# A change to a kernel

A Trainium2 kernel in raw Bass for eight cores. Each change is traced through the code before it is run; then its result is given, and at the end why.

## The inputs

From the reference program:

~~~python
D_MODEL = 2048
BATCH = 1
SEQ = 256
DEPTH = 1
MLA_HEADS = 8
MLA_NOPE = 128
MLA_ROPE = 64
MLA_QK = MLA_NOPE + MLA_ROPE
MLA_V = 128
MLA_Q_RANK = 768
MLA_KV_RANK = 512
MLA_WIDTH = MLA_HEADS * MLA_V
ROPE_THETA = 10000.0
Q_BLOCK = 128
MOBA_HEADS = 8
MOBA_HEAD_DIM = 128
MOBA_WIDTH = MOBA_HEADS * MOBA_HEAD_DIM
MOBA_BLOCK = 256
MOBA_TOPK = 3
MOBA_Q_CHUNK = 16
MIX_WIDTH = MLA_WIDTH + MOBA_WIDTH
IN_SPLITS = [MLA_Q_RANK, MLA_KV_RANK, MLA_ROPE, MOBA_WIDTH, MOBA_WIDTH, MOBA_WIDTH]
IN_COLS = sum(IN_SPLITS)
PEER_HEADS = 8
PEER_NKEYS = 128
PEER_EXPERTS = PEER_NKEYS * PEER_NKEYS
PEER_DKEY = 256
PEER_TOPK = 16
PEER_TOKEN_CHUNK = 128
EPS = 1e-6
NEG = -1e30
kernel_name = 'hymba_mla_moba_peer_layer'
_drawn_inputs = setup_inputs
def setup_inputs(seed: int = 0) -> dict:
    key = jax.random.key(seed)
    ks = jax.random.split(key, 22)
    L = DEPTH
    def nrm(k, shape, scale):
        return jax.random.normal(k, shape, jnp.float32) * scale
    def gain(k, shape):
        return 1.0 + 0.02 * jax.random.normal(k, shape, jnp.float32)
    return {
        'x': nrm(ks[0], (BATCH, SEQ, D_MODEL), 1.0),
        'c': nrm(ks[1], (BATCH, D_MODEL), 1.0),
        'w_ada': nrm(ks[2], (L, D_MODEL, 6 * D_MODEL), 0.5 * D_MODEL ** -0.5),
        'b_ada': nrm(ks[3], (L, 6 * D_MODEL), 0.01),
        'g_pre_mix': gain(ks[4], (L, D_MODEL)),
        'w_in': nrm(ks[5], (L, D_MODEL, IN_COLS), D_MODEL ** -0.5),
        'g_q_lat': gain(ks[6], (L, MLA_Q_RANK)),
        'w_uq': nrm(ks[7], (L, MLA_Q_RANK, MLA_HEADS * MLA_QK), MLA_Q_RANK ** -0.5),
        'g_kv_lat': gain(ks[8], (L, MLA_KV_RANK)),
        'w_ukv': nrm(ks[9], (L, MLA_KV_RANK, MLA_HEADS * (MLA_NOPE + MLA_V)), MLA_KV_RANK ** -0.5),
        'g_out_mla': gain(ks[10], (L, MLA_WIDTH)),
        'g_out_moba': gain(ks[11], (L, MOBA_WIDTH)),
        'w_out': nrm(ks[12], (L, MIX_WIDTH, D_MODEL), MIX_WIDTH ** -0.5),
        'g_post_mix': gain(ks[13], (L, D_MODEL)),
        'g_pre_ffn': gain(ks[14], (L, D_MODEL)),
        'w_peer_q': nrm(ks[15], (L, D_MODEL, PEER_HEADS * PEER_DKEY), D_MODEL ** -0.5),
        'sub_keys_1': nrm(ks[16], (L, PEER_HEADS, PEER_NKEYS, PEER_DKEY // 2), (PEER_DKEY // 2) ** -0.5),
        'sub_keys_2': nrm(ks[17], (L, PEER_HEADS, PEER_NKEYS, PEER_DKEY // 2), (PEER_DKEY // 2) ** -0.5),
        'u_experts': nrm(ks[18], (L, PEER_EXPERTS, D_MODEL), D_MODEL ** -0.5),
        'v_experts': nrm(ks[19], (L, PEER_EXPERTS, D_MODEL), (PEER_HEADS * PEER_TOPK) ** -0.5),
        'g_post_ffn': gain(ks[20], (L, D_MODEL)),
    }
def setup_inputs(seed=0):
    import zlib
    import numpy as np
    out = dict(_drawn_inputs(seed))
    spreads = {}
    factors = {'g_q_lat': 4.474, 'g_post_ffn': 8.0}
    for name, (base, spread) in spreads.items():
        noise = np.random.default_rng([zlib.crc32(name.encode()), seed]).standard_normal(out[name].shape)
        drawn = base * np.exp(spread * noise) if base else spread * noise
        out[name] = __import__('jax').numpy.asarray(drawn.astype(out[name].dtype))
    for name, factor in factors.items():
        out[name] = (out[name] * factor).astype(out[name].dtype)
    return out
~~~

## The kernel

This version passes the check below. Parts that the changes do not touch are left out, as marked.

~~~python
from contextlib import ExitStack
import numpy as np
import concourse.bass as bass
from concourse import mybir
CORES = 8
P = 128
D = 2048
T = 256
OWN = T // CORES
KD = D // P
QR, KVR, ROPE, HD, MH = 768, 512, 64, 128, 8
KQ, KKV = QR // P, KVR // P
HW = MH * HD
NK, PH, PK = 128, 8, 16
EXPERTS = NK * NK
HS = P // OWN
LISTS = 2 * PH // HS
HR = PH // HS
CB = 512
CC = CB // P
EPS = 1e-6
BIG = -1e30
WRING = 4
RING = 4
SLOT = 2 * D
ROWS = 8
QUARTERS = 4
QC = KD // QUARTERS
QW = 2 * QC * P
QT = KD // 4
WT = KD // 2
G_GATE1, G_SHIFT2, G_SCALE2 = QUARTERS, QUARTERS + 1, QUARTERS + 2
ADA_TILES = QUARTERS * QT + 3 * WT
ADA_AT = (28, 34, 36, 38)
G2_RING = 1
MULTI = 5
MULTI_AT = (0, 1, 8, 15, 22)
OUTSIDE = float(2 ** 20)
AHEAD = 2
# ... lines 40 to 42 left out
ACT = mybir.ActivationFunctionType
ALU = mybir.AluOpType
AX = mybir.AxisListType.X
C_ID, C_ROT, C_SUM, C_IOTA = 0, 128, 192, 320
C_SLOPE = 336
C_REL = C_SLOPE + 8
C_LOADED = C_REL + T
C_BIAS = (C_LOADED, C_LOADED + T, C_REL)
C_COS, C_SIN = C_LOADED + 2 * T, C_LOADED + 4 * T
C_PICK = C_SIN + 2 * T
R_GATE1, R_OM, R_SHIFT2, R_SCALE2, R_PF, R_GATE2, R_OF, R_ALL = range(8)
C_ALL = C_PICK + R_ALL * OWN
V_C, V_B, V_PM, V_Q, V_KV, V_ATT, V_ALL = 0, 16, 48, 64, 70, 74, 90
STREAM = (("p1", KD // 2, 2 * (KVR + ROPE + HW)), ("p2", KD, 2 * HW + QR), ("uq", KQ // 2, 2 * MH * (HD + ROPE)),
          ("uk", 1, MH * KVR), ("uv", 1, KKV * HW), ("out", KD // 2, SLOT), ("pq", KD // 2, SLOT),
          ("sub", 1, 2 * PH * NK), ("gate2", KD // 2 - G2_RING, SLOT))
FIRST, END, TILES = {}, {}, []
# ... lines 60 to 62 left out
    END[_name] = len(TILES)
HALVES = ((slice(0, P // 2), slice(P // 2, P)), (slice(P // 2, P), slice(0, P // 2)))
# ... lines 65 to 71 left out
def v_row(n):
    q = n % ROWS
    return 2 * ((END["gate2"] - WRING + q // 2) % WRING) + q % 2
def ada_group(n):
    if n < QUARTERS * QT:
        return n // QT, n % QT, KD // QT, QW
    g, i = divmod(n - QUARTERS * QT, WT)
    return QUARTERS + g, i, KD // WT, D
def ada_done(n):
    g, i, rows, _ = ada_group(n)
    return KD * g + rows * (i + 1)
def places(core):
    return (core * OWN + np.arange(T)) % T
def turns(core):
    half = ROPE // 2
    inv = (np.float32(10000.0) ** (-np.arange(half, dtype=np.float32) / np.float32(half))).astype(np.float32)
    ang = (places(core).astype(np.float32)[:, None] * inv[None, :]).astype(np.float32)
    return np.ascontiguousarray(np.stack([np.tile(f(ang).T.astype(np.float32), (2, 1)) for f in (np.cos, np.sin)], 1))
def tables(core):
# ... lines 91 to 96 left out
    t[:, C_SUM:C_SUM + P] = np.tile(np.eye(OWN, dtype=np.float32), (HS, HS))
# ... lines 98 to 103 left out
    t[:, C_REL:C_REL + T] = np.tile((places(core)[None, :] - q).astype(np.float32), (HS, 1))
    return t
def build(nc, args, out):
    base = -(-nc.sbuf_base // 64) * 64
    def at(name, off, shape, dt=F32):
        return nc.alloc_sbuf_tensor_at(name, shape, dt, offset=base + off)
# ... lines 110 to 127 left out
    stage = at("stage", z + 16384, [P, CB])
    t1 = at("t1", z, [P, CB])
    h2 = at("h2", z + 2048, [P, CB])
# ... lines 131 to 168 left out
    om = at("om", z + 13312, [P, CB])
    pf = at("pf", z + 15360, [P, CB])
    sc2 = at("sc2", z + 17408, [P, CB])
# ... lines 172 to 181 left out
    x1 = at("x1", z + 3456, [P, CB])
    oT = at("oT", z + 5504, [P, 2 * MH, OWN])
# ... lines 184 to 198 left out
    q_ss, o_ss, y_ss, n_ss, f_ss = (small[:, a:b] for a, b in ((80, 81), (82, 84), (84, 85), (85, 86), (86, 87)))
    q_r, o_r, y_r, n_r, f_r = (small[:, a:b] for a, b in ((88, 89), (90, 92), (92, 93), (93, 94), (94, 95)))
    S_Q, S_O, S_Y, S_N, S_F = 128, 130, 132, 133, 134
    rkv = rx[:, 0:T]
# ... lines 203 to 218 left out
    with ExitStack() as ctx:
        ps = ctx.enter_context(nc.psum_tensor("ps", [P, 8, 512], F32))
        def sem(name):
            return ctx.enter_context(nc.semaphore(name))
# ... lines 223 to 227 left out
        v_full = [sem(f"v_full{q}") for q in range(ROWS)]
        w_used, ada_used, ones_ok, c_exp, c_ok = map(sem, ("w_used", "ada_used", "ones_ok", "c_exp", "c_ok"))
        x_sq, x_mm, x_aff, x_root, xr_ok, h_ok = map(sem, ("x_sq", "x_mm", "x_aff", "x_root", "xr_ok", "h_ok"))
        mod_mm, mod_ok, gate1_ev, gate1_mm = map(sem, ("mod_mm", "mod_ok", "gate1_ev", "gate1_mm"))
        p1_ev, kv_sq, kv_mm, kv_aff, kv_root, kv_ok = map(sem, ("p1_ev", "kv_sq", "kv_mm", "kv_aff", "kv_root", "kv_ok"))
        q_sq, q_ev, q_mm, q_aff, q_root, q_ok, mv_ev = map(sem, ("q_sq", "q_ev", "q_mm", "q_aff", "q_root", "q_ok", "mv_ev"))
# ... lines 234 to 238 left out
        ol_mm, ol_ev, o_sq, o_mm, o_aff, o_root, o_nrm, ot_mm, o_ok, sel_ok, csb_ok = map(sem, (
            "ol_mm", "ol_ev", "o_sq", "o_mm", "o_aff", "o_root", "o_nrm", "ot_mm", "o_ok", "sel_ok", "csb_ok"))
        wide_mm, wide_ev = sem("wide_mm"), sem("wide_ev")
        y_sq, y_mm, y_aff, y_root, x1_ok = map(sem, ("y_sq", "y_mm", "y_aff", "y_root", "x1_ok"))
        n_sq, n_mm, n_aff, n_root = map(sem, ("n_sq", "n_mm", "n_aff", "n_root"))
        h2_ok, h2t_mm, h2t_ev, hb_part, hb_rest = map(sem, ("h2_ok", "h2t_mm", "h2t_ev", "hb_part", "hb_rest"))
        pq_ev, pqt_mm, pqt_ev, key_ev, r_peak, r_exp, idx_ok = map(sem, (
            "pq_ev", "pqt_mm", "pqt_ev", "key_ev", "r_peak", "r_exp", "idx_ok"))
# ... lines 247 to 257 left out
        def w_tile(m):
            return wring[:, m % WRING, :]
        turn = cst[0:ROPE, C_COS:C_COS + 4 * T].rearrange("p (f s t) -> p f s t", f=2, s=2)
        def flat(tile):
            return tile.rearrange("p a b -> p (a b)")
        def per_chunk(cols, n=KD, t=OWN):
            return cols.unsqueeze(2).to_broadcast([P, n, t])
        def per_token(row, n=KD, t=OWN):
            return row.unsqueeze(1).to_broadcast([P, n, t])
        def block_rows(j):
            return slice(j * OWN, (j + 1) * OWN)
        @block.sync
        def _(sp):
# ... lines 271 to 274 left out
            for m, (name, i, width) in enumerate(TILES):
                if m >= WRING:
                    sp.wait_ge(w_used, m - WRING + 1)
                i += G2_RING if name == "gate2" else 0
                sp.dma_start(w_tile(m)[:, 0:width], args[f"w_{name}"][i]).then_inc(w_full[m % WRING], 16)
# ... lines 280 to 285 left out
        def _(pool):
# ... lines 287 to 291 left out
            def gather(table, n, own, multi, row, full):
                kind, i = UNITS[n]
                index = own[:, i:i + 1] if kind == "own" else multi[:, i:i + 1]
                pool.indirect_dma_start(row, None, args[table], bass.IndirectOffsetOnAxis(ap=index, axis=0),
                                        bounds_check=EXPERTS - 1, oob_is_err=False).then_inc(full, 16)
            def gather_u(n):
                if n >= ROWS:
                    kind, i = UNITS[n - ROWS]
                    if kind == "own":
                        pool.wait_ge(u_dot, 2 * (i + 1))
                    else:
                        pool.wait_ge(tr_mm, CC * (i + 1))
                gather("u_experts", n, idx, idx_m, u_rows[:, n % ROWS, :], u_full[n % ROWS])
            def gather_v(n):
                if n >= ROWS:
                    pool.wait_ge(v_mm, n - ROWS + 1)
                elif n < ROWS - 2:
                    pool.wait_ge(w_used, END["gate2"] - WRING + n // 2 + 1)
                else:
                    pool.wait_ge(g2_mm, 1)
                gather("v_experts", n, idx_v, idx_mv, v_rows[:, v_row(n), :], v_full[n % ROWS])
# ... lines 313 to 326 left out
        def _(pe):
            mm = nc.tensor.matmul
            def w_wait(m):
                pe.wait_ge(w_full[m % WRING], 16 * (m // WRING + 1))
            def mod_sum(g):
                pe.wait_ge(ada_used, KD * (g + 1))
                for m in range(2 * QC):
                    c0 = 2 * QC * g + m
                    last = mm(ps[:, 7, c0:c0 + 1], acc[:, g % 2, m * P:(m + 1) * P], ones[:, 0:1], start=True, stop=True)
                last.then_inc(mod_mm, 1)
            pe.wait_ge(ones_ok, 1)
            pe.wait_ge(x_sq, 1)
# ... lines 339 to 343 left out
            for c in range(CC):
                last = nc.tensor.transpose(ps[:, 1, c * P:(c + 1) * P], stage[:, c * P:(c + 1) * P], ident)
            last.then_inc(own_mm, 1)
            pe.wait_ge(x_aff, 1)
            pe.wait_ge(own_ev, 1)
            for k in range(KD):
# ... lines 350 to 364 left out
                if k % 2:
                    last.then_inc(w_used, 1)
            for k in range(KD):
                m = FIRST["p2"] + k
# ... lines 369 to 377 left out
                for j in range(HS):
                    n = min(CB, HW + QR - j * CB)
                    last = mm(ps[block_rows(j), 4, 0:n], hT[:, k, 0:OWN], w_tile(m)[:, HW + j * CB:HW + j * CB + n],
                              start=k == 0, stop=k == KD - 1)
                last.then_inc(w_used, 1)
                if k == KD // 2:
                    pe.wait_ge(kv_sq, 1)
# ... lines 385 to 387 left out
                if k == KD // 2 + 2:
                    pe.wait_ge(p1_ev, 7)
                    pe.wait_ge(ada_used, KD * (G_GATE1 + 1))
                    for j in range(HS):
                        last = mm(ps[block_rows(j), 6, :], ones[:, 0:OWN], acc[:, G_GATE1 % 2, j * CB:(j + 1) * CB],
                                  start=True, stop=True)
                    last.then_inc(mod_mm, 1)
            def token_sum(col, n, parts, ready, done):
                pe.wait_ge(ready, 1)
                mm(ps[0:n, 7, col:col + parts.shape[1]], same[0:n, 0:n], parts[0:n], start=True, stop=True).then_inc(done, 1)
            def feature_major(bank, src, done, n=P):
                for c in range(CC):
                    last = nc.tensor.transpose(ps[:, bank, c * P:c * P + n], src[0:n, c * P:(c + 1) * P], ident[0:n, 0:n])
                last.then_inc(done, 1)
            token_sum(S_Q, 3 * OWN, q_ss, q_sq, q_mm)
            pe.wait_ge(q_ev, 1)
            pe.wait_ge(p1_ev, 7)
            for c in range(2):
                last = nc.tensor.transpose(ps[:, 5, c * P:(c + 1) * P], stage[:, c * P:(c + 1) * P], ident)
            last.then_inc(mq_mm, 1)
            pe.wait_ge(kv_ok, 1)
# ... lines 409 to 421 left out
            for c in (2, 3):
                last = nc.tensor.transpose(ps[:, 5, c * P:c * P + 3 * OWN], stage[0:3 * OWN, c * P:(c + 1) * P],
                                           ident[0:3 * OWN, 0:3 * OWN])
            last.then_inc(ql_mm, 1)
            pe.wait_ge(ql_ev, 1)
            for k in range(KQ):
# ... lines 428 to 434 left out
                if k % 2:
                    last.then_inc(w_used, 1)
            pe.wait_ge(uq_tm_ev, 1)
            r0 = 2 * OWN
# ... lines 439 to 449 left out
            for h in range(MH):
                g, j = h // HS, h % HS
                last = mm(ps[block_rows(j), g, :], qn[:, h % CC, h // CC, :], w_tile(m)[:, h * KVR:(h + 1) * KVR],
                          start=True, stop=True)
            last.then_inc(w_used, 1)
            def probs_t(g0):
                for b in range(2):
                    for g in (g0, g0 + 1):
                        last = nc.tensor.transpose(ps[:, 5 + b, g * P:(g + 1) * P], sc[:, g, b * P:(b + 1) * P], ident)
                last.then_inc(pt_mm, 1)
# ... lines 460 to 464 left out
                for g in range(2):
                    c0 = (b % 2) * T + g * P
                    last = nc.tensor.transpose(ps[:, 2 + b // 2, c0:c0 + P], qa_tm[:, g, b * P:(b + 1) * P], ident)
            last.then_inc(qt_mm, 1)
            pe.wait_ge(qa_ev, 2)
            pe.wait_ge(rope_ok, 1)
            for g in range(2):
                for b in range(KKV):
                    mm(ps[:, 4, g * T:(g + 1) * T], qa[:, b, g * P:(g + 1) * P], kvT[:, b, :], start=b == 0, stop=False)
                last = mm(ps[:, 4, g * T:(g + 1) * T], rp[:, g * P:(g + 1) * P], rp[:, T:2 * T], start=False, stop=True)
            last.then_inc(s_mm, 1)
            pe.wait_ge(pt_ev, 1)
            for g in range(2):
                for b in range(2):
                    for j in range(HS):
                        h = g * HS + j
                        mm(ps[block_rows(j), 2, (2 + g) * P:(3 + g) * P], probT[:, b, 2 * P + h * OWN:2 * P + (h + 1) * OWN],
                           mv[:, b, h * HD:(h + 1) * HD], start=b == 0, stop=b == 1)
            pe.wait_ge(s_prob, 2)
            probs_t(0)
            pe.wait_ge(pt_ev, 2)
            for b in range(KKV):
                for t in range(2):
                    last = mm(ps[:, b // 2, (b % 2) * T:(b % 2 + 1) * T], kvtok[:, t, b * P:(b + 1) * P], probT[:, t, 0:T],
                              start=t == 0, stop=t == 1)
            last.then_inc(ol_mm, 1)
            pe.wait_ge(ol_ev, 2)
            m = FIRST["uv"]
            w_wait(m)
            for g in range(2):
                for b in range(KKV):
                    for j in range(HS):
                        h = g * HS + j
                        last = mm(ps[block_rows(j), 2, g * P:(g + 1) * P], ola[:, b, h * OWN:(h + 1) * OWN],
                                  w_tile(m)[:, b * HW + h * HD:b * HW + (h + 1) * HD], start=b == 0, stop=b == KKV - 1)
            last.then_inc(w_used, 1)
            token_sum(S_O, P, o_ss, o_sq, o_mm)
            pe.wait_ge(o_nrm, 1)
            feature_major(3, stage, ot_mm)
            def own_product(name, bank, chunk):
                for k in range(KD):
                    m = FIRST[name] + k // 2
                    if k % 2 == 0:
                        w_wait(m)
                    for j in range(HS):
                        c0 = (k % 2) * D + j * CB
                        last = mm(ps[block_rows(j), bank, :], chunk(k), w_tile(m)[:, c0:c0 + CB],
                                  start=k == 0, stop=k == KD - 1)
                    if k % 2:
                        last.then_inc(w_used, 1)
            def repeated(bank, r, start=True, stop=True):
                for j in range(HS):
                    last = mm(ps[block_rows(j), bank, :], cst[0:R_ALL, C_PICK + r * OWN:C_PICK + (r + 1) * OWN],
                              wide[:, j * CB:(j + 1) * CB], start=start, stop=stop)
                return last
            def mod_wide(g, bank, r):
                pe.wait_ge(ada_used, KD * (g + 1))
                for j in range(HS):
                    mm(ps[block_rows(j), bank, :], ones[:, 0:OWN], acc[:, g % 2, j * CB:(j + 1) * CB], start=True, stop=False)
                repeated(bank, r, start=False).then_inc(mod_mm, 1)
            pe.wait_ge(ld_wide, 16)
            repeated(0, R_GATE1, stop=False)
            pe.wait_ge(gate1_ev, 1)
            for j in range(HS):
                last = mm(ps[block_rows(j), 0, :], ident[:, j * OWN:(j + 1) * OWN], gg2[:, :], start=False, stop=True)
            last.then_inc(gate1_mm, 1)
            pe.wait_ge(o_ok, 1)
            own_product("out", 4, lambda k: oT[:, k, :])
            for bank, r in ((5, R_OM), (6, R_PF), (3, R_OF)):
                repeated(bank, r).then_inc(wide_mm, 1)
            token_sum(S_Y, P, y_ss, y_sq, y_mm)
            mod_wide(G_SHIFT2, 1, R_SHIFT2)
            token_sum(S_N, P, n_ss, n_sq, n_mm)
            mod_wide(G_SCALE2, 2, R_SCALE2)
            pe.wait_ge(wide_ev, 3)
            pe.wait_ge(h2_ok, 1)
            feature_major(3, h2, h2t_mm)
            pe.wait_ge(h2t_ev, 1)
            own_product("pq", 4, lambda k: h2T[:, k % CC, k // CC, :])
            pe.wait_ge(pq_ev, 1)
            feature_major(5, stage, pqt_mm)
            pe.wait_ge(pqt_ev, 1)
            m = FIRST["sub"]
            w_wait(m)
            for c in range(CC):
                for j in range(HS):
                    n = j * LISTS + c
                    last = mm(ps[block_rows(j), 1, c * NK:(c + 1) * NK], pqT[:, c, j, :], w_tile(m)[:, n * NK:(n + 1) * NK],
                              start=True, stop=True)
            last.then_inc(w_used, 1)
            def gate2(lo, hi):
                for i in range(lo, hi):
                    n, m = ADA_TILES + i, FIRST["gate2"] + i - G2_RING
                    if i < G2_RING:
                        pe.wait_ge(ada_full[n % RING], 16 * (n // RING + 1))
                        w = ring[:, n % RING, :]
                    else:
                        w_wait(m)
                        w = w_tile(m)
                    for k in (2 * i, 2 * i + 1):
                        for j in range(HS):
                            c0 = (k % 2) * D + j * CB
                            last = mm(ps[block_rows(j), 7, :], csb[:, k, :], w[:, c0:c0 + CB], start=False, stop=k == KD - 1)
                    last.then_inc(gate_used if i < G2_RING else g2_mm if i == KD // 2 - 1 else w_used, 1)
            pe.wait_ge(csb_ok, 1)
            repeated(7, R_GATE2, stop=False)
            gate2(0, 4)
            pe.wait_ge(tabs_ok, 1)
            for t in range(OWN):
                g = t // 4
                pe.wait_ge(oh_ok, 2 * t + 2)
                if t % 4 == 0 and g >= 2:
                    pe.wait_ge(oht_ev, g - 1)
# ... lines 578 to 598 left out
            def broadcast(t):
                for hf in range(2):
                    if t >= 1:
                        pe.wait_ge(u_dot, 2 * (t - 1) + hf + 1)
                    for n in range(2):
                        c0 = hf * (D // 2) + n * CB
                        last = mm(ps[:, 1 + 2 * hf + n, :], sel[:, t, :], hbw[:, c0:c0 + CB], start=True, stop=True)
                    last.then_inc(bc_mm, 1)
# ... lines 607 to 620 left out
            def shared_sum(s):
                pe.wait_ge(pd_ev, s + 1)
                mm(ps[:, 7, P + s * OWN:P + (s + 1) * OWN], dot_p[:, :], same[:, 0:OWN], start=True, stop=True).then_inc(md_mm, 1)
# ... lines 624 to 628 left out
            def first_half(n):
                kind, i = UNITS[n]
                if kind == "own":
                    broadcast(i)
                else:
                    shared_dots(n, i)
                    shared_sum(i)
# ... lines 636 to 652 left out
        def _(act):
            fn = nc.scalar.activation
            chain = [0]
            def link(ins):
                chain[0] += 1
                ins.then_inc(act_chain, 1)
                act.wait_ge(act_chain, chain[0])
            act.wait_ge(ld_vec, 16)
            fn(cs, vec[:, V_C:V_C + KD], ACT.Exp, scale=-1.0).then_inc(c_exp, 1)
            act.wait_ge(ld_x, 16)
            fn(flat(sqx[:, :, :]), flat(hT[:, :, :]), ACT.Square).then_inc(x_sq, 1)
            fn(stage[:, :].rearrange("p (c j t) -> p c j t", c=CC, j=HS),
               hT[:, :, 0:OWN].rearrange("p (j c) t -> p c j t", c=CC), ACT.Copy).then_inc(own_in, 1)
            act.wait_ge(x_aff, 1)
            fn(rx[:, :], rx[:, :], ACT.Sqrt).then_inc(x_root, 1)
            act.wait_ge(own_mm, 1)
            fn(x1[:, :], ps[:, 1, :], ACT.Copy).then_inc(own_ev, 1)
            act.wait_ge(xr_ok, 1)
            for k in range(KD):
# ... lines 672 to 675 left out
                fn(hT[:, k, :], hT[:, k, :], ACT.Identity, bias=mod[:, c0:c0 + 1],
                   scale=sc1[:, k:k + 1]).then_inc(h_ok, 1)
            act.wait_ge(w_used, END["p1"])
            for b in range(2):
                fn(flat(kvT[:, 2 * b:2 * b + 2, :]), ps[:, b, :], ACT.Copy).then_inc(p1_ev, 1)
# ... lines 681 to 683 left out
            act.wait_ge(p1_ev, 2)
            fn(flat(kvsq[:, :, :]), flat(kvT[:, :, :]), ACT.Square).then_inc(kv_sq, 1)
            act.wait_ge(mod_mm, G_GATE1 + 1)
            fn(gg2[:, :], ps[:, 6, :], ACT.Copy).then_inc(gate1_ev, 1)
            act.wait_ge(kv_aff, 1)
            fn(rkv, rkv, ACT.Sqrt).then_inc(kv_root, 1)
            act.wait_ge(w_used, END["p2"])
            fn(stage[0:3 * OWN, 2 * P:CB], ps[0:3 * OWN, 4, 2 * P:CB], ACT.Square, accum_out=q_ss[0:3 * OWN]).then_inc(q_sq, 1)
            fn(stage[:, 0:2 * P], ps[:, 4, 0:2 * P], ACT.Copy).then_inc(q_ev, 1)
            act.wait_ge(q_aff, 1)
            fn(q_r[0:3 * OWN], q_r[0:3 * OWN], ACT.Sqrt).then_inc(q_root, 1)
            act.wait_ge(mq_mm, 1)
            fn(qT[:, 0:2, :, :].rearrange("p c j t -> p (c j t)"), ps[:, 5, 0:2 * P], ACT.Copy).then_inc(mq_ev, 1)
            for n in range(4):
                fn(mv[:, n // 2, (n % 2) * 512:(n % 2 + 1) * 512], ps[:, n, :], ACT.Copy).then_inc(mv_ev, 1)
            def exps(n, g0):
                act.wait_ge(s_peak, n)
                for g in (g0, g0 + 1):
                    last = fn(sc[:, g, :], sc[:, g, :], ACT.Exp, bias=npeak[:, g:g + 1], accum_out=esum[:, g:g + 1])
                last.then_inc(s_exp, 1)
            def probs_out(n, g0):
                act.wait_ge(pt_mm, n)
                fn(probT[:, :, g0 * P:(g0 + 2) * P], ps[:, 5:7, g0 * P:(g0 + 2) * P], ACT.Copy).then_inc(pt_ev, 1)
            act.wait_ge(kt_mm, 1)
            for t in range(2):
                fn(kvtok[:, t, :], ps[:, 2 + t, :], ACT.Copy).then_inc(kt_ev, 1)
            exps(1, 2)
            act.wait_ge(w_used, END["uq"])
            fn(uq_tm[:, :], ps[0:3 * OWN, 4, :], ACT.Copy).then_inc(uq_tm_ev, 1)
            act.wait_ge(ut_mm, 1)
            fn(rp[:, 0:T], ps[0:ROPE, 5, T:2 * T], ACT.Copy).then_inc(uq_ev, 1)
            fn(qn[:, :, :, :].rearrange("p c j t -> p (c j t)"), ps[:, 5, 0:T], ACT.Copy).then_inc(uq_ev, 1)
            act.wait_ge(w_used, END["uk"])
            for g in range(2):
                fn(qa_tm[:, g, :], ps[:, g, :], ACT.Copy).then_inc(qa_tm_ev, 1)
            probs_out(1, 2)
            act.wait_ge(qt_mm, 1)
            for b in range(2):
                fn(flat(qa[:, 2 * b:2 * b + 2, :]), ps[:, 2 + b, :], ACT.Copy).then_inc(qa_ev, 1)
            exps(2, 0)
            probs_out(2, 0)
            act.wait_ge(ol_mm, 1)
            for b in range(2):
                fn(flat(ola[:, 2 * b:2 * b + 2, :]), ps[:, b, :], ACT.Copy).then_inc(ol_ev, 1)
            act.wait_ge(w_used, END["uv"])
            act.dma_start(wide[:, :], args["wide"]).then_inc(ld_wide, 16)
            for g in range(2):
                last = fn(stage[:, g * T:(g + 1) * T], ps[:, 2, g * T:(g + 1) * T], ACT.Square, accum_out=o_ss[:, g:g + 1])
            last.then_inc(o_sq, 1)
            act.wait_ge(o_aff, 1)
            fn(o_r, o_r, ACT.Sqrt).then_inc(o_root, 1)
            act.wait_ge(w_used, END["out"])
            fn(stage[:, :], ps[:, 4, :], ACT.Square, accum_out=y_ss).then_inc(y_sq, 1)
            for n, (dst, bank) in enumerate(((om, 5), (pf, 6), (gg2, 3))):
                act.wait_ge(wide_mm, n + 1)
                fn(dst[:, :], ps[:, bank, :], ACT.Copy).then_inc(wide_ev, 1)
            act.wait_ge(y_aff, 1)
            fn(y_r, y_r, ACT.Sqrt).then_inc(y_root, 1)
            act.wait_ge(x1_ok, 1)
            fn(stage[:, :], x1[:, :], ACT.Square, accum_out=n_ss).then_inc(n_sq, 1)
            act.wait_ge(n_aff, 1)
            fn(n_r, n_r, ACT.Sqrt).then_inc(n_root, 1)
            act.wait_ge(h2t_mm, 1)
            fn(h2T[:, :, :, :].rearrange("p c j t -> p (c j t)"), ps[:, 3, :], ACT.Copy).then_inc(h2t_ev, 1)
            fn(hb[:, 0, :], h2[:, :], ACT.Copy).then_inc(hb_part, 1)
            for part in (1, 2):
                act.wait_ge(hb_rest, part)
                fn(hb[:, part, :], rest[:, :], ACT.Copy).then_inc(hb_part, 1)
            act.wait_ge(hb_part, 3)
            for part in range(3):
                for j in range(HS):
                    act.dma_start(hbw[block_rows(part), j * CB:(j + 1) * CB], hb[block_rows(j), part, :]).then_inc(hb_ld, 16)
            act.wait_ge(w_used, END["pq"])
            fn(stage[:, :], ps[:, 4, :], ACT.Copy).then_inc(pq_ev, 1)
            act.wait_ge(pqt_mm, 1)
            fn(pqT[:, :, :, :].rearrange("p c j t -> p (c j t)"), ps[:, 5, :], ACT.Copy).then_inc(pqt_ev, 1)
            act.wait_ge(w_used, END["sub"])
            fn(rwork[:, 0:512], ps[:, 1, :], ACT.Copy).then_inc(key_ev, 1)
            act.wait_ge(r_peak, 1)
            fn(gates, gates, ACT.Exp).then_inc(r_exp, 1)
            for g in range(OWN // 4):
                act.wait_ge(oht_mm, g + 1)
                fn(flat(oh1T[:, 4 * g:4 * g + 4, :]), ps[:, 2 + g % 2, :], ACT.Copy).then_inc(oht_ev, 1)
            act.wait_ge(gate_ok, 1)
            act.wait_ge(zero_ok, 1)
            for kind, i in UNITS:
                if kind == "own":
                    act.wait_ge(u_dot, 2 * i + 2)
                    link(fn(gelu[:, i:i + 1], dots[:, i, 0:1], ACT.Gelu, bias=dots[:, i, 1:2]))
                    for to, of in HALVES:
                        last = fn(mixw[to, i, i:i + 1], gelu[of, i:i + 1], ACT.Copy, scale=gate1[of, i:i + 1])
                    last.then_inc(mix_ok, 1)
                    continue
                for c in range(CC):
                    act.wait_ge(tr_mm, CC * i + c + 1)
                    fn(flat(uT[:, CC * c:CC * (c + 1), :]), ps[:, 5 + c % 2, :], ACT.Copy).then_inc(tr_ev, 1)
# ... lines 780 to 785 left out
            act.wait_ge(v_mm, len(UNITS))
            fn(stage[:, :], ps[:, 0, :], ACT.Square, accum_out=f_ss).then_inc(f_sq, 1)
            act.wait_ge(f_aff, 1)
            fn(f_r, f_r, ACT.Sqrt).then_inc(f_root, 1)
        @block.vector
        def _(dve):
            tt, ts, stt = nc.vector.tensor_tensor, nc.vector.tensor_scalar, nc.vector.scalar_tensor_tensor
            copy, rsum_of, recip = nc.vector.tensor_copy, nc.vector.reduce_sum, nc.vector.reciprocal
            chain = [0]
            def link(ins):
                chain[0] += 1
                ins.then_inc(dve_chain, 1)
                dve.wait_ge(dve_chain, chain[0])
            def mean_eps(dst, src, n):
                return ts(dst, src, 1.0 / n, EPS, ALU.mult, ALU.add)
            def ada(lo, hi):
                for n in range(lo, hi):
                    g, i, per_tile, cols = ada_group(n)
                    dve.wait_ge(ada_full[n % RING], 16 * (n // RING + 1))
                    if i == 0 and g >= 2:
                        dve.wait_ge(mod_mm, g - 1)
                    for kk in range(per_tile):
                        k = per_tile * i + kk
                        src, a = ring[:, n % RING, kk * cols:(kk + 1) * cols], acc[:, g % 2, 0:cols]
                        if k == 0:
                            ins = ts(a, src, cs[:, 0:1], None, ALU.mult)
                        else:
                            dve.wait_ge(ada_used, KD * g + k)
                            ins = stt(a, src, cs[:, k:k + 1], a, ALU.mult, ALU.add)
                        ins.then_inc(ada_used, 1)
            def mod_out(g):
                dve.wait_ge(mod_mm, g + 1)
                a, b = 2 * QC * g, 2 * QC * (g + 1)
                link(tt(mod[:, a:b], ps[:, 7, a:b], vec[:, V_B + a:V_B + b], ALU.add))
                stt(sc1[:, g * QC:(g + 1) * QC], mod[:, a + QC:b], 1.0, vec[:, V_PM + g * QC:V_PM + (g + 1) * QC],
                    ALU.add, ALU.mult).then_inc(mod_ok, 1)
            def rms_inverse(r, col, n, summed, affine, root):
                rows_, cols = r.shape
                dve.wait_ge(summed, 1)
                mean_eps(r, ps[0:rows_, 7, col:col + cols], n).then_inc(affine, 1)
                dve.wait_ge(root, 1)
                link(recip(r, r))
            nc.vector.memset(ones[:, :], 1.0).then_inc(ones_ok, 1)
            dve.wait_ge(c_exp, 1)
            link(ts(cs, cs, 1.0, None, ALU.add))
            link(recip(cs, cs))
            tt(cs, cs, vec[:, V_C:V_C + KD], ALU.mult).then_inc(c_ok, 1)
# ... lines 833 to 848 left out
            link(ts(mask, rel, 0.0, BIG, ALU.is_gt, ALU.mult))
            link(stt(near, rel, cst[:, C_SLOPE:C_SLOPE + 1], mask, ALU.mult, ALU.add))
            stt(rel, rel, cst[:, C_SLOPE + 1:C_SLOPE + 2], mask, ALU.mult, ALU.add)
            copy(cst[0:R_ALL, C_PICK:C_PICK + R_ALL * OWN].rearrange("p (r t) -> p r t", r=R_ALL),
                 cst[0:R_ALL, C_ID:C_ID + R_ALL].unsqueeze(2).to_broadcast([R_ALL, R_ALL, OWN]))
# ... lines 854 to 862 left out
            for b in range(KKV):
                ins = stt(kvT[:, b, :], kvT[:, b, :], vec[:, V_KV + b:V_KV + b + 1], rkv, ALU.mult, ALU.mult)
            ins.then_inc(kv_ok, 1)
            ada(ADA_AT[0], ADA_AT[1])
            def biased(n, bank, g0, table, scale):
                dve.wait_ge(s_mm, n)
                for g in range(2):
                    c0 = C_BIAS[table[g]]
                    ins = stt(sc[:, g0 + g, :], ps[:, bank, g * T:(g + 1) * T], scale, cst[:, c0:c0 + T], ALU.mult, ALU.add)
                link(ins)
                link(nc.vector.reduce_max(peak[:, g0:g0 + 2], sc[:, g0:g0 + 2, :], AX))
                ts(npeak[:, g0:g0 + 2], peak[:, g0:g0 + 2], -1.0, None, ALU.mult).then_inc(s_peak, 1)
            def probs(n, g0):
                dve.wait_ge(s_exp, n)
                link(recip(erec[:, g0:g0 + 2], esum[:, g0:g0 + 2]))
                for g in (g0, g0 + 1):
                    ins = ts(sc[:, g, :], sc[:, g, :], erec[:, g:g + 1], None, ALU.mult)
                ins.then_inc(s_prob, 1)
            rms_inverse(q_r[0:3 * OWN], S_Q, QR, q_mm, q_aff, q_root)
            ts(stage[0:3 * OWN, 2 * P:CB], ps[0:3 * OWN, 4, 2 * P:CB], q_r[0:3 * OWN], None, ALU.mult).then_inc(q_ok, 1)
            biased(1, 6, 2, (1, 2), HD ** -0.5)
            dve.wait_ge(ql_mm, 1)
            for c in range(2):
                ins = tt(qT[:, 2 + c, 0:3, :], ps[:, 5, (2 + c) * P:(2 + c) * P + 3 * OWN].rearrange("p (j t) -> p j t", j=3),
                         per_chunk(vec[:, V_Q + 3 * c:V_Q + 3 * c + 3], 3), ALU.mult)
            ins.then_inc(ql_ev, 1)
            probs(1, 2)
            ada(ADA_AT[1], ADA_AT[2])
            dve.wait_ge(rot_mm, 1)
            turned = flat(sc[0:ROPE, 0:2, :])
            tt(turned, ps[0:ROPE, 4, :], sin, ALU.mult)
            link(tt(rp[:, :], rp[:, :], cos, ALU.mult))
            tt(rp[:, :], rp[:, :], turned, ALU.add).then_inc(rope_ok, 1)
            biased(2, 4, 0, (0, 0), (HD + ROPE) ** -0.5)
            probs(2, 0)
            ada(ADA_AT[2], ADA_AT[3])
            rms_inverse(o_r, S_O, HW, o_mm, o_aff, o_root)
            for g in range(2):
                ins = ts(stage[:, g * T:(g + 1) * T], ps[:, 2, g * T:(g + 1) * T], o_r[:, g:g + 1], None, ALU.mult)
            ins.then_inc(o_nrm, 1)
            dve.wait_ge(ot_mm, 1)
            tt(oT[:, :, :], ps[:, 3, :].rearrange("p (k t) -> p k t", k=KD), per_chunk(vec[:, V_ATT:V_ATT + KD]), ALU.mult
               ).then_inc(o_ok, 1)
            copy(sel[:, :, :], same[0:3 * OWN, 0:OWN].unsqueeze(2).to_broadcast([3 * OWN, OWN, P])).then_inc(sel_ok, 1)
            copy(csb[:, :, :], per_chunk(cs)).then_inc(csb_ok, 1)
            copy(ident_b[:, :], ident)
            link(nc.vector.tensor_tensor_scan(count_b[:, :], ones[:, :], ones[:, :], -1.0, ALU.mult, ALU.add))
            ts(down_b[:, :], count_b[:, :], -1.0, float(NK), ALU.mult, ALU.add).then_inc(tabs_ok, 1)
            nc.vector.memset(mixw[:, :, :], 0.0).then_inc(zero_ok, 1)
            ada(ADA_AT[3], ADA_TILES)
            dve.wait_ge(gate1_mm, 1)
            dve.wait_ge(wide_ev, 1)
            link(tt(om[:, :], ps[:, 0, :], om[:, :], ALU.mult))
            tt(t1[:, :], ps[:, 4, :], om[:, :], ALU.mult)
            rms_inverse(y_r, S_Y, D, y_mm, y_aff, y_root)
            dve.wait_ge(own_ev, 1)
            stt(x1[:, :], t1[:, :], y_r, x1[:, :], ALU.mult, ALU.add).then_inc(x1_ok, 1)
            rms_inverse(n_r, S_N, D, n_mm, n_aff, n_root)
            dve.wait_ge(mod_mm, 1 + G_SCALE2)
            dve.wait_ge(wide_ev, 2)
            link(stt(sc2[:, :], ps[:, 2, :], 1.0, pf[:, :], ALU.add, ALU.mult))
            link(stt(h2[:, :], x1[:, :], n_r, sc2[:, :], ALU.mult, ALU.mult))
            tt(h2[:, :], h2[:, :], ps[:, 1, :], ALU.add).then_inc(h2_ok, 1)
            dve.wait_ge(hb_part, 1)
            tt(rest[:, :], h2[:, :], hb[:, 0, :], ALU.subtract).then_inc(hb_rest, 1)
            dve.wait_ge(hb_part, 2)
            tt(rest[:, :], rest[:, :], hb[:, 1, :], ALU.subtract).then_inc(hb_rest, 1)
            def top16(n, vals, out_v, out_i):
                for h in range(n):
                    ins = nc.vector.max(out_v[:, h, 0:8], vals(h))
                link(ins)
                for h in range(n):
                    ins = nc.vector.max_index(out_i[:, h, 0:8], out_v[:, h, 0:8], vals(h))
                link(ins)
                for h in range(n):
                    ins = nc.vector.match_replace(vals(h), out_v[:, h, 0:8], vals(h), -3.4e38)
                link(ins)
                for h in range(n):
                    ins = nc.vector.max(out_v[:, h, 8:16], vals(h))
                link(ins)
                for h in range(n):
                    ins = nc.vector.max_index(out_i[:, h, 8:16], out_v[:, h, 8:16], vals(h))
                link(ins)
            dve.wait_ge(key_ev, 1)
            top16(LISTS, lambda n: keys[:, n, :], top_v, top_i)
            copy(top_f, top_i)
            cand4 = cand.rearrange("p (h a b) -> p h a b", h=HR, a=PK)
            full = [P, HR, PK, PK]
            tv = top_v.rearrange("p (h s) k -> p h s k", s=2)
            tf = top_f.rearrange("p (h s) k -> p h s k", s=2)
            link(tt(cand4, tv[:, :, 0, :].unsqueeze(3).to_broadcast(full),
                    tv[:, :, 1, :].unsqueeze(2).to_broadcast(full), ALU.add))
            top16(HR, lambda h: cand[:, h * PK * PK:(h + 1) * PK * PK], pick_v, pick_s)
            tt(gates, pick_v, pick_v[:, :, 0:1].to_broadcast([P, HR, PK]), ALU.subtract).then_inc(r_peak, 1)
            ts(slot_u[:, 0], pick_s, 4, None, ALU.logical_shift_right)
            link(ts(slot_u[:, 1], pick_s, PK - 1, None, ALU.bitwise_and))
            link(copy(slot_f, slot_u))
            for s in range(2):
                link(tt(cand4, slot_f[:, s].unsqueeze(3).to_broadcast(full),
                        iota.unsqueeze(1).unsqueeze(1).to_broadcast(full), ALU.is_equal))
                link(tt(cand4, cand4, tf[:, :, s, :].unsqueeze(2).to_broadcast(full), ALU.mult))
                link(rsum_of(half_id[:, s], cand4, AX))
            half_1, half_2 = (half_id[:, n].rearrange("p h k -> p (h k)") for n in range(2))
            link(tt(row_id, half_1, half_2, ALU.add))
            link(ts(wrap, row_id, float(NK), -float(NK), ALU.is_ge, ALU.mult))
            link(tt(row_id, row_id, wrap, ALU.add))
            nc.vector.transpose(colT[:, :], half_2)
            link(nc.vector.transpose(rowT[:, :], row_id))
            dve.wait_ge(tabs_ok, 1)
            for t in range(OWN):
                ts(oh1[:, t, :], count_b[:, :], rowT[:, t:t + 1], None, ALU.is_equal).then_inc(oh_ok, 1)
                ts(oh2[:, t, :], count_b[:, :], colT[:, t:t + 1], None, ALU.is_equal).then_inc(oh_ok, 1)
            link(stt(expert, half_1, float(NK), half_2, ALU.mult, ALU.add))
            nc.vector.transpose(idx_f[:, :], expert)
            dve.wait_ge(r_exp, 1)
# ... lines 978 to 981 left out
            dve.wait_ge(cnt_mm, 1)
            link(ts(multi[:, :], ps[:, 1, 0:NK], 2.0, None, ALU.is_ge))
            link(nc.vector.tensor_tensor_scan(rank[:, :], ones[:, :], multi[:, :], 0.0, ALU.mult, ALU.add))
            link(stt(multi[:, :], rank[:, :], float(MULTI), multi[:, :], ALU.is_le, ALU.mult))
            tt(slots[:, :], multi[:, :], rank[:, :], ALU.mult).then_inc(slots_ok, 1)
            link(tt(multi[:, :], multi[:, :], down_b[:, :], ALU.mult))
            link(nc.vector.max(best[:, :], multi[:, :]))
            ahead, col, more = (dec[:, n, :] for n in range(3))
            ts(col, best[:, :], -1.0, float(NK), ALU.mult, ALU.add)
            ts(more, best[:, :], 0.0, OUTSIDE, ALU.is_equal, ALU.mult)
            link(ts(ahead, best[:, :], cst[:, C_SLOPE + 2:C_SLOPE + 3], None, ALU.add))
            link(stt(col, ahead, float(NK), col, ALU.mult, ALU.add))
            link(ts(ahead, ahead, 0.0, float(EXPERTS), ALU.is_lt, ALU.mult))
            link(tt(more, more, ahead, ALU.add))
            tt(idx_m[:, :], col, more, ALU.add)
            for to, of in HALVES:
                ins = tt(idx_mv[to, :], dec[of, 1, :], dec[of, 2, :], ALU.add)
            ins.then_inc(idxm_ok, 1)
            link(copy(gate_p[:, 0, :], gateT[:, :]))
# ... lines 1001 to 1004 left out
            for g in range(OWN // 4):
                dve.wait_ge(look_mm, g + 1)
                for t in range(4 * g, 4 * g + 4):
                    ins = stt(oh2[:, t, :], ps[:, 4 + g % 3, (t % 4) * NK:(t % 4 + 1) * NK], 1.0, oh2[:, t, :],
                              ALU.mult, ALU.mult, accum_out=slot[:, t:t + 1])
                ins.then_inc(look_used, 1)
            dve.wait_ge(look_used, OWN // 4)
            link(ts(off[:, :], slot[:, :], 0.0, OUTSIDE, ALU.is_gt, ALU.mult))
            tt(idx[:, :], idx_f[:, :], off[:, :], ALU.add)
            for to, of in HALVES:
                ins = tt(idx_v[to, :], idx_f[of, :], off[of, :], ALU.add)
            ins.then_inc(idx_ok, 1)
            link(tt(equal, slot[:, :].unsqueeze(2).to_broadcast([P, OWN, MULTI]),
# ... lines 1018 to 1021 left out
            ins.then_inc(gw_ok, 1)
            link(ts(off[:, :], slot[:, :], 0.0, None, ALU.is_equal))
            tt(gate1[:, :], gateT[:, :], off[:, :], ALU.mult).then_inc(gate_ok, 1)
            dve.wait_ge(gam_mm, 1)
# ... lines 1026 to 1029 left out
            dve.wait_ge(g2_mm, 1)
            dve.wait_ge(wide_ev, 3)
            tt(gg2[:, :], ps[:, 7, :], gg2[:, :], ALU.mult).then_inc(g2_ok, 1)
            dve.wait_ge(gam_ok, 1)
            for n, (kind, i) in enumerate(UNITS):
# ... lines 1035 to 1041 left out
                for hf in range(2):
                    dve.wait_ge(bc_mm, 2 * i + hf + 1)
                    half = u_rows[:, n % ROWS, hf * (D // 2):(hf + 1) * (D // 2)]
                    stt(half, half, 1.0, flat(ps[:, 1 + 2 * hf:3 + 2 * hf, :]), ALU.mult, ALU.mult,
                        accum_out=dots[:, i, hf:hf + 1]).then_inc(u_dot, 1)
            dve.wait_ge(g2_ok, 1)
            nc.vector.memset(f_r, 1.0).then_inc(f_pre, 1)
# ... lines 1049 to 1051 left out
            for b in range(2):
                half = slice(b * (CB // 2), (b + 1) * (CB // 2))
                stt(res[:, half], gg2[:, half], f_r, x1[:, half], ALU.mult, ALU.add).then_inc(f_out, 1)
def row_tiles(w, per_tile):
    n = w.shape[1]
    return np.ascontiguousarray(w.reshape(-1, per_tile, P, n).transpose(0, 2, 1, 3).reshape(-1, P, per_tile * n))
def columns(v):
    return np.asarray(v).reshape(-1, P).T
def feature_major(x):
    return x.T.reshape(KD, P, -1).transpose(1, 0, 2)
def kernel(**inputs):
# ... lines 1063 to 1079 left out
    queries = np.concatenate([c for j in range(HS) for c in (
        mq_h[:, 0, j], mq_h[:, 1, j], *((q_k[:, 0, j], q_k[:, 1, j]) if j < 3 else ()))], 1)
    wide = {R_GATE1: bias[4], R_OM: a["g_post_mix"][0], R_SHIFT2: bias[5], R_SCALE2: bias[6], R_PF: a["g_pre_ffn"][0],
            R_GATE2: bias[7], R_OF: a["g_post_ffn"][0]}
    shared = {
        "vec": np.ascontiguousarray(np.concatenate([columns(v) for v in (
# ... lines 1086 to 1102 left out
    for core in range(CORES):
# ... lines 1104 to 1106 left out
    args = {n: nc.dram_tensor(n, v.shape, F32, kind="ExternalInput").ap() for n, v in maps[0].items()}
    out = nc.dram_tensor("out", (P, CB), F32, kind="ExternalOutput").ap()
# ... lines 1109 to 1113 left out
~~~

## The check

Each version is built for the chip and then run in the instruction-level simulator with its race detector on. The run must end, and the outputs must be finite and agree with the reference within bounds. A version can fail by a data race, a semaphore race, a deadlock, NaN or inf, wrong values, a read of memory that it has not written, or a refusal by the build. The simulator fills memory that was never written with NaN and refuses most reads of bytes that still belong to an earlier tile. The race detector takes semaphore waits and drains, with what follows from them, as order. Queue order serves between TensorE's matmuls and transposes, except in the row-tile case below; on another engine it does not order a compute instruction's write after an earlier compute instruction's read, whatever the distance. It also counts as data races, when nothing orders them, two engines on one PSUM bank and 32-partition quadrant, reads included; two matmuls from different row tiles of one tiling mode into one bank and quadrant; and two Pool instructions in which different Q7 cores both read or both write the same 16 partitions, the cores being counted from each operand's start partition. A wait on an engine's compute instruction covers its earlier compute instructions. Most reads of SBUF or PSUM bytes last written under another tensor's name are refused, padding included.

## Change 1, to the kernel above

~~~diff
--- before.py
+++ after.py
@@ -501,7 +501,7 @@
             token_sum(S_O, P, o_ss, o_sq, o_mm)
             pe.wait_ge(o_nrm, 1)
             feature_major(3, stage, ot_mm)
-            def own_product(name, bank, chunk):
+            def own_product(name, bank, chunk, between=lambda k: None):
                 for k in range(KD):
                     m = FIRST[name] + k // 2
                     if k % 2 == 0:
@@ -512,6 +512,7 @@
                                   start=k == 0, stop=k == KD - 1)
                     if k % 2:
                         last.then_inc(w_used, 1)
+                    between(k)
             def repeated(bank, r, start=True, stop=True):
                 for j in range(HS):
                     last = mm(ps[block_rows(j), bank, :], cst[0:R_ALL, C_PICK + r * OWN:C_PICK + (r + 1) * OWN],
@@ -529,13 +530,17 @@
                 last = mm(ps[block_rows(j), 0, :], ident[:, j * OWN:(j + 1) * OWN], gg2[:, :], start=False, stop=True)
             last.then_inc(gate1_mm, 1)
             pe.wait_ge(o_ok, 1)
-            own_product("out", 4, lambda k: oT[:, k, :])
-            for bank, r in ((5, R_OM), (6, R_PF), (3, R_OF)):
-                repeated(bank, r).then_inc(wide_mm, 1)
+            def for_the_norms(k):
+                if k == 5:
+                    for bank, r in ((5, R_OM), (6, R_PF), (3, R_OF)):
+                        repeated(bank, r).then_inc(wide_mm, 1)
+                if k == 9:
+                    mod_wide(G_SHIFT2, 1, R_SHIFT2)
+                if k == 13:
+                    mod_wide(G_SCALE2, 2, R_SCALE2)
+            own_product("out", 4, lambda k: oT[:, k, :], for_the_norms)
             token_sum(S_Y, P, y_ss, y_sq, y_mm)
-            mod_wide(G_SHIFT2, 1, R_SHIFT2)
             token_sum(S_N, P, n_ss, n_sq, n_mm)
-            mod_wide(G_SCALE2, 2, R_SCALE2)
             pe.wait_ge(wide_ev, 3)
             pe.wait_ge(h2_ok, 1)
             feature_major(3, h2, h2t_mm)
@@ -732,11 +737,11 @@
             last.then_inc(o_sq, 1)
             act.wait_ge(o_aff, 1)
             fn(o_r, o_r, ACT.Sqrt).then_inc(o_root, 1)
-            act.wait_ge(w_used, END["out"])
-            fn(stage[:, :], ps[:, 4, :], ACT.Square, accum_out=y_ss).then_inc(y_sq, 1)
             for n, (dst, bank) in enumerate(((om, 5), (pf, 6), (gg2, 3))):
                 act.wait_ge(wide_mm, n + 1)
                 fn(dst[:, :], ps[:, bank, :], ACT.Copy).then_inc(wide_ev, 1)
+            act.wait_ge(w_used, END["out"])
+            fn(stage[:, :], ps[:, 4, :], ACT.Square, accum_out=y_ss).then_inc(y_sq, 1)
             act.wait_ge(y_aff, 1)
             fn(y_r, y_r, ACT.Sqrt).then_inc(y_root, 1)
             act.wait_ge(x1_ok, 1)
@@ -912,17 +917,20 @@
             ada(ADA_AT[3], ADA_TILES)
             dve.wait_ge(gate1_mm, 1)
             dve.wait_ge(wide_ev, 1)
-            link(tt(om[:, :], ps[:, 0, :], om[:, :], ALU.mult))
+            tt(om[:, :], ps[:, 0, :], om[:, :], ALU.mult)
+            dve.wait_ge(mod_mm, 1 + G_SCALE2)
+            dve.wait_ge(wide_ev, 2)
+            link(stt(sc2[:, :], ps[:, 2, :], 1.0, pf[:, :], ALU.add, ALU.mult))
+            dve.wait_ge(w_used, END["out"])
             tt(t1[:, :], ps[:, 4, :], om[:, :], ALU.mult)
             rms_inverse(y_r, S_Y, D, y_mm, y_aff, y_root)
             dve.wait_ge(own_ev, 1)
-            stt(x1[:, :], t1[:, :], y_r, x1[:, :], ALU.mult, ALU.add).then_inc(x1_ok, 1)
+            ins = stt(x1[:, :], t1[:, :], y_r, x1[:, :], ALU.mult, ALU.add)
+            ins.then_inc(x1_ok, 1)
+            dve.wait_ge(x1_ok, 1)
+            tt(sc2[:, :], x1[:, :], sc2[:, :], ALU.mult)
             rms_inverse(n_r, S_N, D, n_mm, n_aff, n_root)
-            dve.wait_ge(mod_mm, 1 + G_SCALE2)
-            dve.wait_ge(wide_ev, 2)
-            link(stt(sc2[:, :], ps[:, 2, :], 1.0, pf[:, :], ALU.add, ALU.mult))
-            link(stt(h2[:, :], x1[:, :], n_r, sc2[:, :], ALU.mult, ALU.mult))
-            tt(h2[:, :], h2[:, :], ps[:, 1, :], ALU.add).then_inc(h2_ok, 1)
+            stt(h2[:, :], sc2[:, :], n_r, ps[:, 1, :], ALU.mult, ALU.add).then_inc(h2_ok, 1)
             dve.wait_ge(hb_part, 1)
             tt(rest[:, :], h2[:, :], hb[:, 0, :], ALU.subtract).then_inc(hb_rest, 1)
             dve.wait_ge(hb_part, 2)
~~~

### Trace

1. The diff in order.
 - `own_product` gains `between`, called after each k.
 - `for_the_norms` runs `repeated` into banks 5, 6, 3 at k=5, `mod_wide` into bank 1 at k=9 and into bank 2 at k=13. The later copies go. Semaphores touched: wide_mm, mod_mm, and a wait on ada_used.
 - Scalar: the three copies out of banks 5, 6, 3 (wide_ev) now precede the wait on `w_used, END["out"]` and the Square of bank 4 (y_sq).
 - Vector: `om` loses its link; `sc2` is formed from bank 2 before `t1`; a wait on `w_used, END["out"]` is added; `sc2` is multiplied by `x1`; `h2` becomes one stt reading bank 1.

2. TensorE, k=5. Are banks 5, 6 and 3 free? Banks 5 and 6 were last read by `probs_out(2, 0)`, and `pe.wait_ge(pt_ev, 2)` came earlier. Bank 3 was read by the `oT` tt, closed by `pe.wait_ge(o_ok, 1)`, which stands in front of own_product. The operand `wide` was loaded under `pe.wait_ge(ld_wide, 16)`. All three are free.

3. TensorE, k=9 and k=13. Bank 1 was read by the `ola` copies; `pe.wait_ge(ol_ev, 2)` covers both. Bank 2 was read by the Square for o_sq (token_sum S_O waits o_sq) and by the ts for o_nrm (`pe.wait_ge(o_nrm, 1)`). No engine still holds either bank.

4. Accumulation. Bank 4 has start at k=0 and stop at k=15, with matmuls to other banks between. By the Trainium skill's PSUM page a first matmul clears bits only in its own bank and the quadrants written, so bank 4's partial sums survive first matmuls in banks 5, 6, 3, 1 and 2. In bank 1, each quadrant j gets start=True from `ones` and then start=False from `repeated`, as mod_wide is written. The sums hold.

5. Could the new ada_used waits deadlock? Groups: n 0-15 are g 0-3, 16-23 g 4, 24-31 g 5, 32-39 g 6. At k=9 TensorE wants ada_used 16*6 = 96, and at k=13, 112. The vector engine reaches 112 in `ada(ADA_AT[3], ADA_TILES)`, n = 38 and 39, issued before its wait on gate1_mm. Its own gate there is only ada_full, since `i == 0` is false for n=38, 39; n=32 waited mod_mm 5, met by the p2 part. The ring loads are in left-out lines; the printed sync loop has none. The third group's copies need only wide_mm from k=5. Neither engine's wait points back at an unfinished matmul of "out", so no cycle appears.

6. Semaphore counts. mod_mm: groups 0-4 give 5, shift2 6, scale2 7. The vector wait `mod_mm, 1 + G_SCALE2` = 7 is met at k=13. w_used: p1 8, p2 16, uq 3, uk 1, uv 1, out 8, so END["out"] = 37, reached by the last matmul of k=15. x1_ok is incremented once and now waited on by two engines, which is legal.

7. Scalar copies at k=5 on. The copy into gg2 follows wide_mm 3, a TensorE instruction after the gate1 matmuls that read gg2, so that read is past. om and pf are written earlier than before; their bases depend on left-out values of z, so aliasing with a live buffer cannot be judged from the printed lines.

8. Bank 4 after the product: who reads it, and in what order? Scalar: `act.wait_ge(w_used, END["out"])`, then `fn(stage[:, :], ps[:, 4, :], ACT.Square, accum_out=y_ss).then_inc(y_sq, 1)`. Vector: `dve.wait_ge(w_used, END["out"])`, then `tt(t1[:, :], ps[:, 4, :], om[:, :], ALU.mult)`. Both wait for w_used 37 and both read all 128 partitions of bank 4.

9. Does any earlier wait on the vector queue cover the Square? Its waits before `t1` are gate1_mm 1, wide_ev 1, mod_mm 7, wide_ev 2, its own chain, and w_used 37. Previously `dve.wait_ge(wide_ev, 1)` did this: the scalar engine issued the Square first and the om copy after it, so wide_ev 1 covered the Square. Now the copies stand before the Square, so wide_ev 1 or 2 says only that om and pf are copied. The first event that follows the Square is y_mm, waited on inside `rms_inverse(y_r, ...)`, issued after `t1`.

10. Does anything order them the other way? The scalar wait in front of the Square is w_used 37, which does not depend on `t1`; its next wait is y_aff, after the Square. So neither read is ordered against the other. The PSUM page counts ScalarE and VectorE reading the same bank and quadrant together as a collision, reads included, and the check counts it as a data race. Both wake on the same increment, so overlap is also likely in time whenever neither queue is late.

11. Vector data hazards elsewhere. The unlinked `om` tt: the linked `sc2` stt after it waits on the chain, which covers earlier vector work, so `t1` reads a finished om. `t1` itself is covered by the link on recip in rms_inverse before x1 uses it. x1 to `sc2`: `dve.wait_ge(x1_ok, 1)`. `sc2` to `h2`: the recip link in the second rms_inverse. All close.

12. New h2 expression: (sc2·x1)·n_r + bank 1 equals the old x1·n_r·sc2 + bank 1. The stt has a single PSUM tensor input, legal on VectorE. Bank 1 was finished before mod_mm 7. The arithmetic is preserved.

13. Bank 7: TensorE writes S_N after n_sq, which follows x1_ok, which follows the vector read of S_Y. Bank 3: `feature_major(3, h2, ...)` still waits wide_ev 3. Both remain ordered.

14. Weighing: the schedule of matmuls and waits closes, and the values agree. The one fault is bank 4, read by the scalar Square and by the vector `t1` with no order either way, present on every schedule for a detector that works from waits. The forecast is a data race through a PSUM bank conflict at bank 4.

Verdict before the run: it fails with a data race (chance of passing: 4 in 100).

### Result

The version failed with a data race.

~~~text
PsumBankConflict: PSUM bank conflict (core 0): Activation READ(ps) and the earlier DVE READ(ps) both use PSUM bank 4, partitions 0-31, and nothing orders them: the earlier instruction is DVE instruction #175 and engine Activation is only synchronized with DVE instructions through #172.
Prior Instruction I-3105 : DVE TensorTensor wait:S[w_used]>=37 out=[dt.float32@t1_67_set:[[512, 128], [1, 512]]] in=[dt.float32@ps_set+2048:[[4096, 128], [1, 512]], dt.float32@om_106_set:[[512, 128], [1, 512]]] op=AluOpType.mult 
Current Instruction I-2449 : ACT Activation wait:S[w_used]>=37 out=[dt.float32@stage_66_set:[[512, 128], [1, 512]], dt.float32@small_115_set+84:[[128, 128], [1, 1]]] in=[dt.float32@ps_set+2048:[[4096, 128], [1, 512]], 0, 1, 0] func=ActivationFunctionType.Square  update:S[y_sq]++1
~~~

## Trying a fix

Steps 8 to 10 found this fault. DVE I-3105 is the `t1` tt, ACT I-2449 the Square with y_sq; both wait for w_used 37 and read bank 4. The repair orders `t1` behind the Square through y_sq, which includes w_used 37 and leaves the early copies in place.

~~~diff
--- before.py
+++ after.py
@@ -922,5 +922,5 @@
             dve.wait_ge(wide_ev, 2)
             link(stt(sc2[:, :], ps[:, 2, :], 1.0, pf[:, :], ALU.add, ALU.mult))
-            dve.wait_ge(w_used, END["out"])
+            dve.wait_ge(y_sq, 1)
             tt(t1[:, :], ps[:, 4, :], om[:, :], ALU.mult)
             rms_inverse(y_r, S_Y, D, y_mm, y_aff, y_root)
~~~

The Square waits for the whole product and raises y_sq, so `t1` follows both the matmuls and the other read of bank 4. No cycle arises: the Square needs only w_used 37 and the copies, none of which waits for `t1`. y_sq stays at 1, and TensorE also waits for 1. The remaining risk is a second race hidden behind the first, through aliases in left-out lines of `om`, `pf` or `sc2`, now written earlier. That risk is small. Chance of passing: 88 in 100.

The patched version passed the check.

The run confirms that the wait on `y_sq` orders both reads of bank 4 and that no second fault shows in the simulator; the patched version was not run on a chip. The patch cures the fault. It gives up only the overlap of `t1` with the Square, which the shared bank forbids, and keeps the rest of the change. The aliasing that the forecast feared would rest on left-out lines, and the run reports none.

## Why change 1 failed

The deciding rule, two engines on one bank and quadrant with reads included, comes from the check and from the PSUM page of the Trainium skill. Before the change the Square stood ahead of the `om` copy on the scalar queue, so `dve.wait_ge(wide_ev, 1)` covered it too.

That page reports ScalarE and VectorE reads colliding on trn2, with error 1004 and mostly wrong data, so on a chip the data read could be wrong whenever the two overlap. The failing version was not run on one.

The trace in hindsight. The forecast was right. Steps 9 and 10 decided it.

Step 5 is false in "Its own gate there is only ada_full": for n=38 and 39, k runs 12 to 15 and `dve.wait_ge(ada_used, KD * g + k)` also waits, for 108 to 111. The vector engine raises those counts itself, so the conclusion stands.

Step 5 on the ring loads and step 7 on the bases of om and pf rest on left-out lines. The patched version keeps both arrangements and passes, which settles those doubts for the simulator.

To carry over. When instructions on one queue are reordered, list every wait on a semaphore raised by a moved instruction or by one that it passes, and check which reads and writes that wait used to cover. Two engines released by the same count still need an order between their accesses to one PSUM bank and quadrant, reads included.
